# A change to a kernel

A Trainium2 kernel in raw Bass. Each change is traced through the code before it is run; then its result is given, and at the end why.

## The inputs

From the reference program:

~~~python
D_MODEL = 1024
BATCH = 1
SEQ = 256
DEPTH = 2
CHUNK = 64
D_MIX = D_MODEL
POOL_WINDOWS = (2, 4, 8, 16)
N_POOL_GROUPS = len(POOL_WINDOWS)
D_POOL = D_MIX // 4
POOL_GC = D_POOL // N_POOL_GROUPS
D_SGU = D_MIX // 2
SGU_HEADS = 4
SGU_HD = D_SGU // SGU_HEADS
SGU_BLOCK = 128
D_CONV = D_MIX - D_POOL - D_SGU
CONV_W = 3
D_IN = D_POOL + 2 * D_SGU + 3 * D_CONV
SPLITS = (D_POOL, D_POOL + D_SGU, D_POOL + 2 * D_SGU, D_POOL + 2 * D_SGU + D_CONV, D_POOL + 2 * D_SGU + 2 * D_CONV)
D_FF = (7 * D_MODEL) // 2
N_EXPERTS = 8
TOP_K = 2
N_DENSE = (DEPTH + 1) // 2
N_MOE = DEPTH // 2
EPS = 1e-6
Q_BLOCK = 128
D_MIX_2 = D_MODEL
N_HEADS = 8
QK_NOPE = 64
QK_ROPE = 32
QK_DIM = QK_NOPE + QK_ROPE
V_DIM = 64
Q_LORA = 384
KV_LORA = 256
ATTN_W = N_HEADS * V_DIM
CONV_W_2 = D_MIX_2 - ATTN_W
CONV_K = 31
D_FF_2 = 2816
ROPE_THETA = 10000.0
IN_COLS = Q_LORA + KV_LORA + QK_ROPE + 2 * CONV_W_2
_drawn_inputs = setup_inputs
def setup_inputs(seed=0):
    out = dict(first_inputs(seed))
    for name, value in second_inputs(seed + 1).items():
        if name != "x":
            out[name + "_2"] = value
    return out
def setup_inputs(seed=0):
    import zlib
    import numpy as np
    out = dict(_drawn_inputs(seed))
    spreads = {}
    factors = {'sgu_ln_b': 2.846,
     'router_b': 3.614,
     'ffn1_norm_2': 4.349,
     'mix_norm_2': 4.208,
     'q_latent_norm_2': 8.0,
     'kv_latent_norm_2': 8.0,
     'q_norm_2': 8.0,
     'k_norm_2': 8.0,
     'conv_ln_g_2': 4.111,
     'conv_ln_b_2': 4.411,
     'ffn2_norm_2': 5.109}
    for name, (base, spread) in spreads.items():
        noise = np.random.default_rng([zlib.crc32(name.encode()), seed]).standard_normal(out[name].shape)
        drawn = base * np.exp(spread * noise) if base else spread * noise
        out[name] = __import__('jax').numpy.asarray(drawn.astype(out[name].dtype))
    for name, factor in factors.items():
        out[name] = (out[name] * factor).astype(out[name].dtype)
    return out
~~~

## The kernel

This version passes the check below. Parts that the changes do not touch are left out, as marked.

~~~python
from contextlib import ExitStack
import numpy as np
import concourse.bass as bass
from concourse import mybir
F32 = mybir.dt.float32
F32R = mybir.dt.float32r
I32 = mybir.dt.int32
ACT = mybir.ActivationFunctionType
ALU = mybir.AluOpType
AX = mybir.AxisListType.X
P = 128
T = 256
TT = T // P
D = 1024
KD = D // P
F1 = 3584
F2 = 2816
FW = 256
NE = 8
PIECE = KD * FW
RING = 6
HRING = 3
# ... lines 23 to 25 left out
PAD = 16
# ... lines 27 to 36 left out
STEPS1 = F1 // FW
STEPS2 = F2 // FW
# ... lines 39 to 45 left out
MIX2_SIZES = (KD * FW,) * 6 + (KD * 160, 2 * D, 2 * NH * QK, NH * QK) + (2 * D,) * 4
# ... lines 47 to 52 left out
def plan():
    stages = []
    at = dict(B=0, S=0, M=0, W=0, F=0)
    def stage(kind, layer, pieces, steps=0, **more):
# ... lines 57 to 59 left out
        at["M"] += kind != "post"
        at["W"] += kind not in ("post", "moe")
        at["F"] += steps if kind in ("ffn1", "ffn2a", "ffn2b") else 0
    for l in range(2):
        stage("mix1", l, MIX1_PIECES)
        if l == 0:
            stage("ffn1", 0, 3 * STEPS1, STEPS1, n=STEPS1)
        else:
            stage("moe", 0, 3 * STEPS1 * NE, STEPS1 * NE, n=STEPS1)
    stage("post", 0, 0)
    for l in range(2):
        stage("ffn2a", l, 3 * STEPS2, STEPS2, n=STEPS2)
        stage("mix2", l, MIX2_PIECES)
# ... lines 73 to 75 left out
def build(nc, A, rope, out):
    stages = plan()
    with ExitStack() as ctx:
# ... lines 79 to 82 left out
        raw = sb("raw", [P, RING, PIECE])
        lo = nc.alloc_sbuf_tensor_at("lo", [P, RING, PIECE], F32R, offset=nc.sbuf_base - 4 * RING * PIECE)
        hi = sb("hi", [P, HRING, PIECE], F32R)
        x = sb("x", [P, TT, D])
        xn = sb("xn", [P, TT, D])
        xhl = sb("xhl", [P, KD, 2 * T], F32R)
        xh, xl = xhl[:, :, 0:T], xhl[:, :, T:2 * T]
# ... lines 90 to 99 left out
        before = sb("before", [P, P])
# ... lines 101 to 117 left out
        routw = sb("routw", [P, KD, NE])
        rwh = sb("rwh", [P, KD, NE], F32R)
        rwl = sb("rwl", [P, KD, NE], F32R)
# ... lines 121 to 164 left out
        apad = s1("apad", [P, 2, PAD + T])
        w2 = s1("w2", [P, 2, PAD + T])
        w4 = s1("w4", [P, 2, PAD + T])
        w8 = s1("w8", [P, 2, PAD + T])
        w16 = s1("w16", [P, 2, PAD + T])
# ... lines 170 to 188 left out
        xT = nc.alloc_sbuf_tensor_at("xT", [P, KD, T], F32, offset=base)
# ... lines 190 to 212 left out
        bank = [banks[:, i, :] for i in range(8)]
# ... lines 214 to 218 left out
        class Ring:
            def __init__(self, tag):
                self.raw_full = [sem(f"{tag}raw_full{s}") for s in range(RING)]
                self.hi_done = sem(f"{tag}hi_done")
                self.lo_done = sem(f"{tag}lo_done")
                self.multiplied = sem(f"{tag}multiplied")
# ... lines 225 to 239 left out
        main = Ring("")
# ... lines 241 to 259 left out
        xl_done = sem("xl_done")
# ... lines 261 to 274 left out
        def gain_of(st):
# ... lines 276 to 278 left out
            if st["kind"] == "moe":
                return A["norm2_g"][1]
            return A[{"mix1": "norm1_g", "ffn1": "norm2_g", "ffn2a": "ffn1_norm_2", "mix2": "mix_norm_2",
                      "ffn2b": "ffn2_norm_2"}[st["kind"]]][l]
        whole_at = [st["B"] + m for st in stages if st["kind"] == "mix2" for m in MIX2_WHOLE]
        def split_no(S, c):
            return c - sum(w < c for w in whole_at) if S is main else c
        def hslot(S, c):
            return split_no(S, c) % HRING
# ... lines 288 to 298 left out
        for st in real:
            put(3, ("gain", st["M"]), gain_of(st), KD)
        for p in posts[:2]:
            put(3, ("post", p["layer"]), gain_of(p), KD)
        for l in range(2):
            put(0, ("group", l), A["group_g"][l], KD)
            put(0, ("cw", l), A["conv_w"][l].rearrange("a c -> (a c)"), CW * 2)
            put(0, ("cb", l), A["conv_b_2"][l], 4)
            put(0, ("clg", l), A["conv_ln_g_2"][l], 4)
            put(0, ("clb", l), A["conv_ln_b_2"][l], 4)
            put(0, ("ql", l), A["q_latent_norm_2"][l], QL // P)
            put(0, ("kvl", l), A["kv_latent_norm_2"][l], KVL // P)
            put(0, ("sb", l), A["sgu_b"][l].rearrange("h i -> (h i)"), SH)
            put(1 + l, ("cw2", l), A["conv_w_2"][l].rearrange("a c -> (a c)"), CK * 4)
        def col(name, i, n=1):
            tile, at = where[name]
            return chan[:, tile, at + i:at + i + n]
        def after(st):
            return next((n for n in stages[st["Q"] + 1:] if n["kind"] != "post"), None)
        def weights_of(st):
            l = st["layer"]
            if st["kind"] == "ffn1":
                return A["ffn_w_gate"], A["ffn_w_up"], A["ffn_w_down"]
# ... lines 322 to 328 stand in the diff
        Y_BANKS = (4, 0, 1, 5)
        def by_group(s):
            return s[:, 8:14].rearrange("p (t g) -> p t g", t=2)
        def bank_end(c, n):
            return min(n, c // 2 * 2 + 2)
        def whole(b):
            return b[:, :].rearrange("p (s t) -> p s t", s=2)
        def both(b):
            return banks[:, b:b + 2, 0:T]
        def rbc_over(n):
            return rbc[:, :].unsqueeze(1).to_broadcast([P, n, T])
        def turned_h():
            return bank[TURNED_H][:, 0:2 * P].rearrange("p (s t) -> p s t", s=2)
        SPILL = dict(kind="moe", layer=0, n=STEPS1, B=RING, S=1)
        def sp_load(sp, S, c, i, src, n):
            if not isinstance(i, int) or c >= RING:
                sp.wait_ge(S.multiplied, c - RING + 1 + 6 * i)
            sp.dma_start(raw[:, c % RING, 0:n], src).then_inc(S.raw_full[c % RING], 16)
# ... lines 347 to 357 left out
        def sp_ffn(sp, S, st, wg, wu, wd, e=0):
# ... lines 359 to 376 left out
        def _(sp):
            for st in stages:
                k, l = st["kind"], st["layer"]
                if k == "mix1":
                    for m in range(MIX1_PIECES):
                        sp_load(sp, main, st["B"] + m, 0, A["mix1_pieces"][l, m], PIECE)
                elif k == "mix2":
# ... lines 384 to 388 left out
                elif k == "moe":
# ... lines 390 to 399 left out
                elif k in ("ffn1", "ffn2a", "ffn2b"):
# ... lines 401 to 406 left out
        def act_hi(act, S, c, i, n=PIECE):
            act.wait_ge(S.raw_full[c % RING], 16 * (c // RING + 1 + i))
            if not isinstance(i, int) or c >= HRING:
                act.wait_ge(S.multiplied, split_back(S, c, HRING) + 1 + 6 * i)
            nc.scalar.copy(hi[:, hslot(S, c), 0:n], raw[:, c % RING, 0:n]).then_inc(S.hi_done, 1)
        def act_silu(act, S, c, i, t):
            act.wait_ge(S.multiplied, c + 1 + 6 * i)
            act.wait_ge(S.hf_done, t)
            nc.scalar.activation(sg[:, 0, :], bank[GATE][:, 0:FW], ACT.Silu).then_inc(S.sg_done, 1)
        def act_round_h(act, S, c, i, t, turned0=0):
            act.wait_ge(S.multiplied, c + 1 + 6 * i)
# ... lines 418 to 428 left out
        def act_ffn(act, st):
            B, n, S0, F0 = st["B"], st["n"], st["S"], st["F"]
            def gate(j, c, i):
                act.wait_ge(main.multiplied, c + 1 + 6 * i)
# ... lines 433 to 437 left out
            def up(j, c, i):
                act.wait_ge(main.multiplied, c + 1 + 6 * i)
# ... lines 440 to 445 left out
            def step(j, m, q):
                gate(j, gate_at(B, m), q)
                up(j, gate_at(B, m) + 1, q)
                act.wait_ge(main.multiplied, rows_at(B, m - 1) + 1 + 6 * q)
# ... lines 450 to 455 left out
            if after(st):
# ... lines 457 to 459 left out
        def last_steps(act, st, step, round_h, gate, up):
            B, n = st["B"], st["n"]
            def of(j, m, q):
# ... lines 463 to 466 left out
                act.wait_ge(main.multiplied, gate_at(B, m) + 2)
                act.wait_ge(gsum_made, st["F"] + j + 1)
                nc.scalar.copy(part[:, :, :], banks[:, UP2:UP2 + 2, T:2 * T]).then_inc(part_done, 1)
                act.wait_ge(main.multiplied, rows_at(B, m - 1) + 1)
                round_h(j)
            return of
        def act_norm(act, st):
            M, post = st["M"], post_before(st)
            nc.scalar.preload_act_table(ACT.Sqrt)
            for k in range(KD):
                act.wait_ge(turned, 4 * M + k // 2 + 1)
                nc.scalar.activation(xh[:, k, :], bank[TURN[k // 2]][:, k % 2 * T:(k % 2 + 1) * T], ACT.Copy,
                                     scale=col(("gain", M), k)).then_inc(xh_done, 1)
            for t in range(TT):
                if M:
                    act.wait_ge(x_done, 4 * M)
# ... lines 483 to 486 left out
            if post:
                for t in range(TT):
                    act.wait_ge(ev("xg_done"), TT * post["layer"] + t + 1)
                    act.wait_ge(ssq_done, TT * M + t + 1)
# ... lines 491 to 494 left out
            act.wait_ge(var_done, M + 1)
# ... lines 496 to 507 left out
        def act_gathered(act, S, e, halves=(0, 1)):
            for b in halves:
                act.wait_ge(S.gathered, 4 * e + b + 1)
                nc.scalar.copy(xh[:, 4 * b:4 * b + 4, 0:P],
                               bank[4 + b][:, :].rearrange("p (k s) -> p k s", k=4)).then_inc(S.gh_done, 1)
        def act_experts(act, S, st):
# ... lines 514 to 520 left out
            def expert(e, last):
# ... lines 522 to 539 left out
                act.wait_ge(S.multiplied, B + 3 * n + 6 * i0)
# ... lines 541 to 552 left out
        def act_mix1(act, st):
# ... lines 554 to 556 left out
            act.wait_ge(main.multiplied, B + 4)
            act.wait_ge(rt_done, st["M"] + 1)
# ... lines 559 to 581 left out
            for i in range(2):
                act.wait_ge(main.multiplied, B + 7 + i)
# ... lines 584 to 590 left out
            turned_y(lambda k: xh[:, k, :], MIDDLE, 2)
            act_hi(act, main, B + 11, 0)
        def act_mix2(act, st):
# ... lines 594 to 596 left out
            act.wait_ge(xl_done, 8 * (st["M"] + 1))
            for k in range(KD):
                nc.scalar.activation(xT[:, k, :], bank[TURN[k // 2]][:, k % 2 * T:(k % 2 + 1) * T], ACT.Copy,
                                     scale=col(("gain", st["M"]), k)).then_inc(ev("xT_done"), 1)
# ... lines 601 to 614 left out
            act.wait_ge(main.multiplied, B + 5)
# ... lines 616 to 619 left out
            act.wait_ge(main.multiplied, B + 6)
# ... lines 621 to 625 left out
            act.wait_ge(main.multiplied, B + 7)
# ... lines 627 to 637 left out
            for n, (h, t) in enumerate(HALVES):
                if n < 3:
                    act.wait_ge(ev("qkv_mm"), 6 * l + n + 1)
                else:
                    act.wait_ge(main.multiplied, B + 8)
# ... lines 643 to 655 left out
            for n, (h, t) in enumerate(HALVES):
                if n < 3:
                    act.wait_ge(ev("qkv_mm"), 6 * l + 4 + n)
                else:
                    act.wait_ge(main.multiplied, B + 10)
# ... lines 661 to 693 left out
            for b in range(2):
                act.wait_ge(ev("cat_turned"), 4 * l + b + 1)
                nc.scalar.copy(xh[:, 2 * b:2 * b + 2, :], bank[b][:, :].rearrange(
# ... lines 697 to 700 left out
            for b in range(2):
# ... lines 702 to 707 left out
                nc.scalar.copy(xh[:, 4 + 2 * b:6 + 2 * b, :], acc[:, 2 * b:2 * b + 2, :]).then_inc(ev("cath_out"), 1)
            act_hi(act, main, B + 13, 0)
        @block.scalar
        def _(act):
# ... lines 712 to 717 left out
            for st in real:
# ... lines 719 to 722 left out
                if k == "mix1":
                    act_mix1(act, st)
                elif k == "mix2":
                    act_mix2(act, st)
                elif k == "moe":
# ... lines 728 to 742 left out
                        act.nop()
                    act.end_ifs()
                else:
                    act_ffn(act, st)
                if after(st) and k not in ("ffn1", "ffn2a", "ffn2b"):
                    act_ahead(act, after(st))
            act_last_norm(act)
        def pe_cols(pe, S, c, i, bk, w, free=()):
            pe.wait_ge(S.lo_done, split_no(S, c) + 1 + 6 * i)
            for s, v in free:
                pe.wait_ge(s, v)
            r, hr = c % RING, hslot(S, c)
            for s in range(2):
                o = bank[bk][:, s * w:(s + 1) * w]
                for k in range(KD):
                    a = k * FW + s * P
                    pe.matmul(o, hi[:, hr, a:a + P], xh[:, k, 0:w], start=(k == 0), stop=False)
# ... lines 760 to 765 stand in the diff
            for t in range(nt):
                o = bank[bk[t]][:, t * stride:t * stride + cn]
                for n, k in enumerate(ks):
                    wgt = slice(n * row + c0, n * row + c0 + cn)
                    tk = slice(t * P, t * P + P)
                    pe.matmul(o, xh[:, x0 + k, tk], hi[:, hr, wgt], start=(first and n == 0), stop=False)
                    pe.matmul(o, xh[:, x0 + k, tk], lo[:, r, wgt], start=False, stop=False)
                    mm = pe.matmul(o, xl[:, x0 + k, tk], hi[:, hr, wgt], start=False, stop=(last and n == len(ks) - 1))
            return mm
        def pe_cols2(pe, c, i, b, blocks=(0, 1)):
            r, hr = c % RING, hslot(main, c)
            for s in blocks:
                for k in range(KD):
                    a = k * FW + s * P
                    pe.matmul(bank[b + s][:, :], hi[:, hr, a:a + P], xhl[:, k, :], start=(k == 0), stop=False,
                              skip_group_check=True)
                    mm = pe.matmul(bank[b + s][:, 0:T], lo[:, r, a:a + P], xhl[:, k, 0:T], start=False,
                                   stop=(k == KD - 1), skip_group_check=True)
            return mm
        def pe_turn_x(pe, M, half):
            if M:
                pe.wait_ge(x_done, 4 * (M - 1) + 2 * half + 2)
            for k in range(4 * half, 4 * half + 4):
                for t in range(TT):
                    mm = pe.transpose(bank[TURN[k // 2]][:, k % 2 * T + t * P:k % 2 * T + t * P + P],
                                      x[:, t, k * P:k * P + P], ident[:, :])
                if k % 2:
                    mm.then_inc(turned, 1)
        def pe_last_rows(pe, st, c, ah, al):
            pe.wait_ge(main.lo_done, split_no(main, c) + 1)
            r, hr = c % RING, hslot(main, c)
            nxt = after(st)
            for n, (h, t) in enumerate(((0, 0), (0, 1), (1, 0), (1, 1))):
                if n == 3 and nxt:
                    pe_turn_x(pe, nxt["M"], 0)
                tk = slice(t * P, t * P + P)
                for s in range(2):
                    wgt = slice(s * D + h * 512, s * D + h * 512 + 512)
                    for a, w in ((ah, hi[:, hr]), (ah, lo[:, r]), (al, hi[:, hr])):
# ... lines 805 to 812 stand in the diff
            for t in range(TT):
                mm = pe.transpose(bank[R_BANK][:, t * P:t * P + P], rb[:, t, :], ident[:, :])
            mm.then_inc(rb_turned, 1)
        def pe_rows(pe, S, c, i, ah, al, nt, first=False, last=False):
            pe.wait_ge(S.lo_done, split_no(S, c) + 1 + 6 * i)
            r, hr = c % RING, hslot(S, c)
            for s in range(2):
                for t in range(nt):
                    tk = slice(t * P, t * P + P)
                    for h in range(2):
                        o = bank[DOWN[2 * t + h]][:, :]
                        wgt = slice(s * D + h * 512, s * D + h * 512 + 512)
                        pe.matmul(o, ah[:, s, tk], hi[:, hr, wgt], start=(first and s == 0), stop=False,
                                  skip_group_check=True)
                        pe.matmul(o, ah[:, s, tk], lo[:, r, wgt], start=False, stop=False, skip_group_check=True)
                    for h in range(2):
                        o = bank[DOWN[2 * t + h]][:, :]
                        wgt = slice(s * D + h * 512, s * D + h * 512 + 512)
                        mm = pe.matmul(o, al[:, s, tk], hi[:, hr, wgt], start=False, stop=(last and s == 1),
                                       skip_group_check=True)
            return mm.then_inc(S.multiplied, 1)
        def open_down(pe, nb):
            for b in range(nb):
                pe.matmul(bank[DOWN[b]][:, :], zeros[:, 0:P], zeros[:, :], start=True, stop=False,
                          skip_group_check=True)
        def pe_gate(pe, S, c, i, t):
            pe_by_token(pe, S, c, i, GATE, [(S.sg_done, t)]).then_inc(S.multiplied, 1)
        def pe_up(pe, S, c, i, t):
            pe_by_token(pe, S, c, i, UP, [(S.hf_done, t)]).then_inc(S.multiplied, 1)
        def pe_by_token(pe, S, c, i, bk, free):
            pe.wait_ge(S.lo_done, split_no(S, c) + 1 + 6 * i)
            for s, v in free:
                pe.wait_ge(s, v)
            return pe_toks(pe, S, c, (bk,), FW, nt=1)
# ... lines 847 to 856 left out
                pe_turn_h(pe, S, S0 + j - 1)
                pe_up(pe, S, gate_at(B, m) + 1, i0 + q, S0 + j)
                pe.wait_ge(S.hl_done, S0 + j)
                pe_rows(pe, S, rows_at(B, m - 1), i0 + q, hh, hl, 1)
            return step
        def pe_ffn(pe, st):
            B, n, S0, F0, M = st["B"], st["n"], st["S"], st["F"], st["M"]
            def step(j, m, q):
                g, u, d = gate_at(B, m), gate_at(B, m) + 1, rows_at(B, m - 1)
                pe.wait_ge(main.lo_done, split_no(main, g) + 1 + 6 * q)
                pe.wait_ge(gsum_made, F0 + j)
                pe_cols2(pe, g, q, GATE2).then_inc(main.multiplied, 1)
                pe.wait_ge(main.lo_done, split_no(main, u) + 1 + 6 * q)
                pe.wait_ge(usum_made, F0 + j)
                pe_cols2(pe, u, q, UP2).then_inc(main.multiplied, 1)
                pe.wait_ge(main.hl_done, S0 + j)
                pe_rows(pe, main, d, q, hh, hl, TT)
# ... lines 874 to 879 stand in the diff
                    pe.matmul(bank[GATE2 + s][:, :], hi[:, hr, a:a + P], xhl[:, k, :], start=(k == 0), stop=False,
                              skip_group_check=True)
                    mm = pe.matmul(bank[GATE2 + s][:, 0:T], lo[:, r, a:a + P], xhl[:, k, 0:T], start=False,
                                   stop=(k == KD - 1), skip_group_check=True)
            mm.then_inc(main.multiplied, 1)
            pe.wait_ge(main.lo_done, split_no(main, B + 1) + 1)
            pe_cols2(pe, B + 1, 0, UP2, (0,))
            pe_turn_r(pe, st)
            pe_cols2(pe, B + 1, 0, UP2, (1,)).then_inc(main.multiplied, 1)
            pe.wait_ge(rbc_done, sum(s["kind"] != "moe" for s in real[:M]) + 1)
            open_down(pe, 4)
            in_steps(pe, n, step)
            pe.wait_ge(main.hl_done, S0 + n)
            pe_last_rows(pe, st, B + 3 * n - 1, hh, hl)
        def pe_turn(pe, src, banks, chunks, signal):
            for k in chunks:
                for t in range(TT):
# ... lines 897 to 956 left out
                    pe_gather(pe, S, e + 1, S0 + n - 1)
                pe.wait_ge(S.hl_done, S0 + n)
                pe_rows(pe, S, B + 3 * n - 1, i0, hh, hl, 1, last=True)
                if not last:
                    begin(B + 3 * n, i0, e + 1)
                pe.wait_ge(S.yl_done, 2 * e + 2)
                if last:
                    for b in range(4):
                        spread(e, b)
                else:
                    step1(e + 1, before=e)
            begin(B, 0, 0)
            step1(0)
            with pe.Fori(0, NE - 1) as e:
                expert(e, False)
            expert(NE - 1, True)
        def pe_mix1(pe, st):
# ... lines 974 to 980 stand in the diff
                        pe.wait_ge(ev("y_raw"), 2 * l + 1)
                    pe.wait_ge(main.lo_done, split_no(main, n) + 1)
                    pe_toks(pe, main, n, (bk, bk), FW).then_inc(main.multiplied, 1)
                if m == 0:
                    pe_turn_r(pe, st)
                if m == 2:
                    pe.wait_ge(ev("pool_in"), l + 1)
                    pe.wait_ge(ev("poolw_in"), 64)
                    for t in range(TT):
                        for c in range(2):
                            mm = pe.matmul(bank[6][:, t * 256 + c * P:t * 256 + c * P + P], dT[:, c, t * P:t * P + P],
                                           poolw[:, l, c, :], start=True, stop=True)
                    mm.then_inc(ev("pool_out"), 1)
                if m == 3:
                    pe.wait_ge(ev("conv_in"), l + 1)
                    for t in range(TT):
                        for c in range(2):
# ... lines 998 to 1008 left out
                mm.then_inc(ev("sgu_out"), 1)
            pe.wait_ge(ev("yl_out"), 8 * l + 4)
            pe_rows(pe, main, B + 8, 0, yah[:, 0:2, :], yal[:, 0:2, :], TT, first=True)
            pe.wait_ge(ev("y_ready"), 2 * (l + 1))
            pe_turn(pe, y1, Y_BANKS, MIDDLE, ev("y_turned"))
            pe_rows(pe, main, B + 9, 0, yah[:, 2:4, :], yal[:, 2:4, :], TT)
            pe.wait_ge(ev("yl_out"), 8 * (l + 1))
            pe_rows(pe, main, B + 10, 0, xh[:, 2:4, :], xl[:, 2:4, :], TT)
            pe_last_rows(pe, st, B + 11, xh[:, 4:6, :], xl[:, 4:6, :])
        def pe_raw_wait(pe, c):
            pe.wait_ge(main.raw_full[c % RING], 16 * (c // RING + 1))
        def pe_whole_cols(pe, c, row, a0, n, out):
            for k in range(KD):
                mm = pe.matmul(out, raw[:, c % RING, k * row + a0:k * row + a0 + n], xT[:, k, :], start=(k == 0),
                               stop=(k == KD - 1))
            return mm
        def pe_mix2(pe, st):
            B, l = st["B"], st["layer"]
# ... lines 1027 to 1035 stand in the diff
                    mm = pe_whole_cols(pe, B + m, FW, s * P, P, bank[b][:, s * T:s * T + T])
                mm.then_inc(main.multiplied, 1)
            pe_raw_wait(pe, B + 6)
            pe_whole_cols(pe, B + 6, 160, 0, P, bank[7][:, 0:T])
            pe_whole_cols(pe, B + 6, 160, P, ROPE, bank[7][0:ROPE, T:2 * T]).then_inc(main.multiplied, 1)
            pe_raw_wait(pe, B + 7)
            pe.wait_ge(ev("lat_out"), 11 * l + 2)
            pe.wait_ge(ev("gate_out"), 8 * (l + 1))
            r = (B + 7) % RING
            for n, (h, t) in enumerate(HALVES):
                for k in range(2):
                    mm = pe.matmul(bank[KV_BANKS[t][h]][:, :], latT[:, 3 + k, t * P:t * P + P],
                                   raw[:, r, k * D + h * 512:k * D + h * 512 + 512], start=(k == 0), stop=(k == 1))
                mm.then_inc(ev("qkv_mm") if n < 3 else main.multiplied, 1)
                if n == 1:
                    pe.wait_ge(ev("lat_out"), 11 * (l + 1))
                    for g, cs in enumerate(((0, 1, 2), (3, 4))):
                        for u in range(TT):
# ... lines 1054 to 1065 left out
            for n, (h, t) in enumerate(HALVES):
                for k in range(3):
                    at = (k * NH * QK if k < 2 else 0) + h * 4 * QK
                    mm = pe.matmul(bank[Q_BANKS[t][h]][:, 0:4 * QK], latT[:, k, t * P:t * P + P],
                                   raw[:, (B + (8 if k < 2 else 9)) % RING, at:at + 4 * QK], start=(k == 0), stop=(k == 2))
                    if n == 3 and k >= 1:
                        mm.then_inc(main.multiplied, 1)
# ... lines 1073 to 1091 left out
            for i in range(NH + 2):
                if i < NH:
# ... lines 1094 to 1099 left out
                    pe.matmul(b[:, 0:P], qkT[0:QK, h, 0:P], qkT[0:QK, NH + h, 0:P], start=True, stop=False,
                              skip_group_check=True)
                    pe.matmul(b[:, 64:P], early[0:1, :], never[0:1, :], start=False, stop=True, skip_group_check=True)
                    pe.matmul(b[:, P:3 * P], qkT[0:QK, h, P:T], qkT[0:QK, NH + h, :], start=False, stop=False,
                              skip_group_check=True)
                    pe.matmul(b[:, P + 192:3 * P], early[0:1, :], never[0:1, :], start=False, stop=True,
                              skip_group_check=True).then_inc(ev("score_out"), 1)
# ... lines 1107 to 1132 left out
            pe_rows(pe, main, B + 10, 0, xh[:, 0:2, :], xl[:, 0:2, :], TT, first=True)
            pe.wait_ge(ev("c_ready"), l + 1)
            pe_turn(pe, xn, (None, None, 0, 1), range(4, 8), ev("cat_turned"))
            pe_rows(pe, main, B + 11, 0, xh[:, 2:4, :], xl[:, 2:4, :], TT)
            pe.wait_ge(ev("catl_out"), 4 * l + 4)
            pe_rows(pe, main, B + 12, 0, xh[:, 4:6, :], xl[:, 4:6, :], TT)
            pe_last_rows(pe, st, B + 13, xh[:, 6:8, :], xl[:, 6:8, :])
        def pe_router(pe):
            pe.wait_ge(ev("rwl_out"), 1)
            for t in range(TT):
                for k in range(KD):
                    for n, (a, b) in enumerate(((xh, rwh), (xh, rwl), (xl, rwh), (xl, rwl))):
                        mm = pe.matmul(bank[6][:, t * NE:t * NE + NE], a[:, k, t * P:t * P + P], b[:, k, :],
                                       start=(k == 0 and n == 0), stop=(k == KD - 1 and n == 3))
# ... lines 1147 to 1156 left out
            pe.wait_ge(ev("odd_rows_in"), 16 * len(staged[1::2]))
            for tile, n in enumerate(used):
                pe.transpose(bank[0][:, tile * P:tile * P + n], stage_rows[0:n, tile, :],
                             ident[0:n, 0:n]).then_inc(ev("chan_turned"), 1)
            pe.wait_ge(ev("ws_in"), 16)
            for l in range(2):
                for h in range(SH):
                    mm = pe.transpose(bank[(3, 1)[l]][:, h * P:h * P + P], stage_ws[:, l, h, :], ident[:, :])
                mm.then_inc(ev("ws_turned"), 1)
            pe.wait_ge(ev("const_pool"), N_POOL)
            pe.wait_ge(ev("const_vec"), N_VEC)
        @block.tensor
        def _(pe):
            pe.wait_ge(ev("ident_out"), 1)
            for t in range(TT):
                pe.wait_ge(x_loaded[t], 16)
            pe_turn_x(pe, 0, 0)
            pe_turn_x(pe, 0, 1)
# ... lines 1175 to 1181 stand in the diff
                elif k == "mix2":
                    pe_mix2(pe, st)
                elif k == "moe":
                    pe_router(pe)
                    pe.wait_ge(ev("h2l_out"), 2)
                    pe_experts(pe, main, st)
                    pe.wait_ge(ev("spill_known"), 1)
                    flag = pe.value_load(spill[0:1, 0:1])
                    with pe.If(flag > 0):
                        pe.wait_ge(main.added, 4 * NE + 1)
                        pe.wait_ge(ev("spill_set"), 1)
                        pe_experts(pe, again, SPILL)
                        pe.wait_ge(again.added, 4 * NE + 1)
# ... lines 1195 to 1201 stand in the diff
        def _(pool):
            g = nc.gpsimd
            n = 0
            def link(ins):
                nonlocal n
                n += 1
                ins.then_inc(pchain, 1)
                pool.wait_ge(pchain, n)
            def load_gain(q):
                pool.dma_start(gains[:, :], wide_gains[q].partition_broadcast(P)).then_inc(gain_in, 16)
            link(g.memset(ident[:], 0.0))
            g.affine_select(out=ident[:], in_=ident[:], compare_op=ALU.not_equal, fill=1.0, base=0,
                            pattern=[[-1, P]], channel_multiplier=1).then_inc(ev("ident_out"), 1)
            for tile, at, rows, ap in staged[1::2]:
                pool.dma_start(stage_rows[at:at + rows, tile, :], ap).then_inc(ev("odd_rows_in"), 16)
            pool.dma_start(stage_ws[:], A["sgu_w"].rearrange("l h i j -> i l h j")).then_inc(ev("ws_in"), 16)
            link(g.memset(ones[:], 1.0))
# ... lines 1219 to 1255 left out
        def _(dve):
            v = nc.vector
            count = [0]
            def note(ins):
                count[0] += 1
                ins.then_inc(chain, 1)
# ... lines 1262 to 1270 left out
            def lo_piece(S, c, i, n=PIECE):
                dve.wait_ge(S.hi_done, split_no(S, c) + 1 + 6 * i)
                v.tensor_tensor(lo[:, c % RING, 0:n], raw[:, c % RING, 0:n], hi[:, hslot(S, c), 0:n].bitcast(F32),
                                ALU.subtract).then_inc(S.lo_done, 1)
            def hidden(S, c, i, t):
                dve.wait_ge(S.sg_done, t + 1)
                dve.wait_ge(S.multiplied, c + 1 + 6 * i)
                dve.wait_ge(S.hl_done, t)
                v.tensor_tensor(hf[:, 0, :], sg[:, 0, :], bank[UP][:, 0:FW], ALU.mult).then_inc(S.hf_done, 1)
# ... lines 1280 to 1283 left out
            def step_of(S, st, e):
                B, S0, i0 = st["B"], st["S"] + st["n"] * e, st["n"] // 2 * e
                def step(j, m, q):
                    lo_piece(S, gate_at(B, m), i0 + q)
                    hidden(S, gate_at(B, m - 1) + 1, i0 + q, S0 + j - 1)
                    lo_piece(S, gate_at(B, m) + 1, i0 + q)
                    lo_piece(S, rows_at(B, m - 1), i0 + q)
                    rest_h(S, S0 + j - 1)
                return step
            def ffn(st):
                B, n, S0, F0 = st["B"], st["n"], st["S"], st["F"]
                def gate(j):
# ... lines 1296 to 1298 left out
                    v.tensor_tensor(gsum[:, :, :], gsum[:, :, :], rbc_over(2), ALU.mult).then_inc(gsum_done, 1)
                def scale(j):
                    dve.wait_ge(main.sg_done, S0 + j + 1)
                    v.tensor_tensor(sg[:, :, :], sg[:, :, :], rbc_over(2), ALU.mult).then_inc(sg_scaled, 1)
# ... lines 1303 to 1313 left out
                def step(j, m, q):
# ... lines 1315 to 1317 left out
                    lo_piece(main, c + 3, q)
                    scale(j)
                    up(j)
                    if not last or after(st):
                        lo_piece(main, c + 4, q)
                    rest(j)
                    if not last:
                        lo_piece(main, rows_at(B, m - 1) + 3, q)
                lo_piece(main, B + 2, 0)
                gate(0)
                lo_piece(main, B + 3, 0)
                scale(0)
                up(0)
                lo_piece(main, B + 4, 0)
                rest(0)
                in_steps(dve, n, step)
            def turned_rest_x(M, chunks):
                for k in chunks:
                    dve.wait_ge(xh_done, 8 * M + bank_end(k, KD))
                    v.scalar_tensor_tensor(xl[:, k, :], bank[TURN[k // 2]][:, k % 2 * T:(k % 2 + 1) * T],
                                           col(("gain", M), k), xh[:, k, :].bitcast(F32), ALU.mult,
                                           ALU.subtract).then_inc(xl_done, 1)
            def join(st, factor, end):
                nxt = after(st)
                for n, (h, t) in enumerate(((0, 0), (0, 1), (1, 0), (1, 1))):
                    if n == 3:
                        if nxt:
                            turned_rest_x(nxt["M"], range(4))
                        dve.wait_ge(main.multiplied, end)
# ... lines 1347 to 1351 left out
                if nxt:
                    turned_rest_x(nxt["M"], range(4, 8))
                    lo_piece(main, nxt["B"] + 1, 0)
            def norm(st):
                M, post = st["M"], post_before(st)
                if post:
                    dve.wait_ge(gain_in, 16 * (post["layer"] + 2))
                    dve.wait_ge(x_done, 4 * M)
                    for t in range(TT):
                        v.tensor_tensor(xn[:, t, :], x[:, t, :], gains[:, :], ALU.mult).then_inc(ev("xg_done"), 1)
                dve.wait_ge(ssq_done, TT * M + TT)
# ... lines 1363 to 1372 left out
                dve.wait_ge(std_done, M + 1)
# ... lines 1374 to 1379 left out
                if st["kind"] == "moe":
                    return
                n = sum(s["kind"] != "moe" for s in real[:M])
# ... lines 1383 to 1390 left out
                v.tensor_copy(rbc[:, :], bank[R_BANK][:, 0:T]).then_inc(rbc_done, 1)
                dve.wait_ge(rbc_done, n + 1)
            def last_norm():
                M = len(real)
                dve.wait_ge(ssq_done, TT * M + TT)
                v.tensor_scalar(var[:, 0:2], ssq[:, 0:2], 1.0 / D, EPS, ALU.mult, ALU.add).then_inc(var_done, 1)
                dve.wait_ge(std_done, M + 1)
                link(v.reciprocal(rstd[:, 0:2], std[:, 0:2]))
                dve.wait_ge(gain_in, 64)
                for t in range(TT):
                    v.scalar_tensor_tensor(x[:, t, :], x[:, t, :], rstd[:, t:t + 1], gains[:, :], ALU.mult,
                                           ALU.mult).then_inc(ev("out_ready"), 1)
            def turned_rest(dst, src, gain, high, signal):
                v.scalar_tensor_tensor(dst, src, gain, high.bitcast(F32), ALU.mult, ALU.subtract).then_inc(signal, 1)
            def mix1(st):
                B, l = st["B"], st["layer"]
                note(v.memset(apad[:, :, 0:PAD], 0.0))
                link(v.memset(zpad[:, :, 0:CW - 1], 0.0))
# ... lines 1409 to 1415 stand in the diff
                link(v.tensor_tensor(w2[:, :, 1:N], apad[:, :, 1:N], apad[:, :, 0:N - 1], ALU.add))
                link(v.tensor_tensor(w4[:, :, 3:N], w2[:, :, 3:N], w2[:, :, 1:N - 2], ALU.add))
                link(v.tensor_tensor(w8[:, 1, 7:N], w4[:, 1, 7:N], w4[:, 1, 3:N - 4], ALU.add))
                link(v.tensor_tensor(w16[:, 1, 15:N], w8[:, 1, 15:N], w8[:, 1, 7:N - 8], ALU.add))
                for g, wsum in enumerate((w2, w4, w8, w16)):
                    pr, c = slice(g % 2 * 64, g % 2 * 64 + 64), g // 2
                    note(v.tensor_tensor(dT[pr, c, :], wsum[pr, c, PAD:N], invc[pr, c, :], ALU.mult))
                settle()
                v.tensor_tensor(dT[:, :, :], dT[:, :, :], apad[:, :, PAD:N], ALU.subtract).then_inc(ev("pool_in"), 1)
                lo_piece(main, B + 4, 0)
                dve.wait_ge(main.multiplied, B + 3)
                link(v.tensor_tensor(gcT[:, :, :], bank[7][:, :].rearrange("p (c t) -> p c t", c=2),
                                     rbc2[:, :].unsqueeze(1).to_broadcast([P, 2, T]), ALU.mult))
                link(v.tensor_tensor(zpad[:, :, CW - 1:], gcT[:, :, :], bank[2][:, :].rearrange(
                    "p (c t) -> p c t", c=2), ALU.mult))
                for c in range(2):
                    note(v.tensor_scalar(zc[:, c, :], zpad[:, c, 0:T], col(("cw", l), c), None, ALU.mult))
                settle()
# ... lines 1434 to 1440 left out
                lo_piece(main, B + 5, 0)
# ... lines 1442 to 1453 left out
                lo_piece(main, B + 6, 0)
# ... lines 1455 to 1473 left out
                dve.wait_ge(main.multiplied, B + 6)
# ... lines 1475 to 1484 left out
                lo_piece(main, B + 7, 0)
# ... lines 1486 to 1499 left out
                lo_piece(main, B + 8, 0)
                lo_piece(main, B + 9, 0)
# ... lines 1502 to 1509 left out
                lo_piece(main, B + 10, 0)
                rest_y(lambda k: xl[:, k, :], lambda k: xh[:, k, :], MIDDLE, 4)
                lo_piece(main, B + 11, 0)
                lo_piece(main, B + MIX1_PIECES, 0)
# ... lines 1514 to 1574 left out
            def gathered_rest(S, e):
                for b in range(2):
                    dve.wait_ge(S.gathered, 4 * e + b + 3)
                    v.tensor_copy(xl[:, 4 * b:4 * b + 4, 0:P], bank[(6, 4)[b]][:, :].rearrange(
                        "p (k s) -> p k s", k=4)).then_inc(S.gl_done, 1)
            def experts(S, st, pass_):
# ... lines 1581 to 1583 left out
                if S is again:
                    lo_piece(S, B, 0)
                    lo_piece(S, B + 1, 0)
# ... lines 1587 to 1592 left out
                def expert(e, last):
# ... lines 1594 to 1604 left out
                    lo_piece(S, B + 3 * n - 1, i0)
                    if not last:
                        lo_piece(S, B + 3 * n, i0)
                    rest_h(S, S0 + n - 1)
                    if not last:
                        gathered_rest(S, e + 1)
                        lo_piece(S, B + 3 * n + 1, i0)
# ... lines 1612 to 1620 left out
                    lo_piece(S, gate_at(B, 1), i1)
                    hidden(S, B + 1, i1, S0 + n)
                    lo_piece(S, gate_at(B, 1) + 1, i1)
                    for b in range(3):
                        add(e, b)
                    lo_piece(S, rows_at(B, 0), i1)
# ... lines 1627 to 1631 left out
            def mix2(st):
# ... lines 1633 to 1637 left out
                lo_piece(main, B + 2, 0)
# ... lines 1639 to 1658 left out
                def gated(c):
                    dve.wait_ge(main.multiplied, B + c + 1)
# ... lines 1661 to 1669 left out
                lo_piece(main, B + 3, 0)
# ... lines 1671 to 1759 left out
                for h in range(NH):
# ... lines 1761 to 1768 left out
                    if h in (2, 4):
                        lo_piece(main, B + 10 + (h == 4), 0)
# ... lines 1771 to 1780 left out
                def cat_rest(b, src, to):
                    v.tensor_tensor(xl[:, to:to + 2, :], src, xh[:, to:to + 2, :].bitcast(F32),
# ... lines 1783 to 1800 left out
                lo_piece(main, B + 12, 0)
# ... lines 1802 to 1804 left out
                lo_piece(main, B + 13, 0)
                lo_piece(main, B + MIX2_PIECES, 0)
                join(st, 1.0, B + MIX2_PIECES)
            def constants():
                v.memset(zeros[:].bitcast(F32), 0.0).then_inc(ev("const_vec"), 1)
                for s, n in ((again.hi_done, RING), (again.lo_done, RING), (again.multiplied, RING),
# ... lines 1811 to 1813 left out
                for s in range(RING):
# ... lines 1815 to 1829 left out
                for st in real:
                    if post_before(st):
                        a, b = col(("gain", st["M"]), 0, KD), col(("post", post_before(st)["layer"]), 0, KD)
# ... lines 1833 to 1840 left out
            for s in range(2):
                lo_piece(main, s, 0)
            constants()
            turned_rest_x(0, range(KD))
            for st in real:
                k = st["kind"]
                norm(st)
                if k == "mix1":
                    mix1(st)
                elif k == "mix2":
                    mix2(st)
                elif k == "moe":
                    router(st)
                    experts(main, st, 0)
                    flag = dve.value_load(spill[0:1, 0:1])
                    with dve.If(flag > 0):
                        experts(again, SPILL, 1)
# ... lines 1858 to 1865 stand in the diff
                    join(st, 1.0 if k == "ffn1" else 0.5, st["B"] + 3 * st["n"])
            last_norm()
N_SMALL = 8
N_POOL = 4
N_VEC = 2
NAMES = [
    "x", "norm1_g", "w_in", "pool_w", "pool_scale", "sgu_ln_g", "sgu_ln_b", "sgu_w", "sgu_b", "conv_w", "group_g",
    "w_out", "norm2_g", "ffn_w_gate", "ffn_w_up", "ffn_w_down", "router_w", "router_b", "moe_w_gate", "moe_w_up",
    "moe_w_down", "final_g", "ffn1_norm_2", "ffn1_w_gate_2", "ffn1_w_up_2", "ffn1_w_down_2", "mix_norm_2",
    "w_in_2", "q_latent_norm_2", "w_uq_2", "kv_latent_norm_2", "w_ukv_2", "q_norm_2", "k_norm_2", "conv_w_2",
    "conv_b_2", "conv_ln_g_2", "conv_ln_b_2", "w_out_2", "ffn2_norm_2", "ffn2_w_gate_2", "ffn2_w_up_2",
    "ffn2_w_down_2", "post_norm_2",
]
def by_cols(w, c0, n):
    return w[:, c0:c0 + n].reshape(-1, P, n).transpose(1, 0, 2).reshape(P, -1)
def by_picks(w, cols):
    return by_cols(np.concatenate([w[:, c:c + n] for c, n in cols], axis=1), 0, sum(n for _, n in cols))
def by_rows(w, r0, n):
    return w[r0:r0 + n].reshape(-1, P, w.shape[1]).transpose(1, 0, 2).reshape(P, -1)
def gate_pieces(w):
    return np.stack([by_cols(w, c, FW) for c in range(0, w.shape[1], FW)])
def down_pieces(w):
    return np.stack([by_rows(w, r, FW) for r in range(0, w.shape[0], FW)])
def laid_out(inputs):
    a = {name: np.asarray(inputs[name]) for name in NAMES}
    mix1 = [[by_cols(a["w_in"][l], c, FW) for c in MIX1_COLS] + [by_rows(a["w_out"][l], r, FW) for r in MIX1_ROWS]
            for l in range(2)]
    mix2 = [[by_picks(a["w_in_2"][l], cols) for cols in MIX2_COLS]
            + [by_rows(a["w_ukv_2"][l], 0, 256), by_rows(a["w_uq_2"][l], 0, 256), by_rows(a["w_uq_2"][l], 256, 128)]
            + [by_rows(a["w_out_2"][l], r, FW) for r in range(0, D, FW)] for l in range(2)]
    a["mix1_pieces"] = np.stack([np.stack(p) for p in mix1])
    a["mix2_pieces"] = np.stack([np.concatenate([p.reshape(-1) for p in ps]) for ps in mix2])
# ... lines 1898 to 1918 left out
~~~

## The check

Each version is built for the chip and then run in the instruction-level simulator with its race detector on. The run must end, and the outputs must be finite and agree with the reference within bounds. A version can fail by a data race, a semaphore race, a deadlock, NaN or inf, wrong values, a read of memory that it has not written, or a refusal by the build. The simulator fills memory that was never written with NaN and refuses most reads of bytes that still belong to an earlier tile. The race detector takes semaphore waits and drains, with what follows from them, as order. Queue order serves between TensorE's matmuls and transposes, except in the row-tile case below; on another engine it does not order a compute instruction's write after an earlier compute instruction's read, whatever the distance. It also counts as data races, when nothing orders them, two engines on one PSUM bank and 32-partition quadrant, reads included; two matmuls from different row tiles of one tiling mode into one bank and quadrant; and two Pool instructions in which different Q7 cores both read or both write the same 16 partitions, the cores being counted from each operand's start partition. A wait on an engine's compute instruction covers its earlier compute instructions. Most reads of SBUF or PSUM bytes last written under another tensor's name are refused, padding included.

## Change 1, to the kernel above

~~~diff
--- before.py
+++ after.py
@@ -322,7 +322,7 @@
             w = "ffn1" if st["kind"] == "ffn2a" else "ffn2"
             return A[f"{w}_w_gate_2"][l], A[f"{w}_w_up_2"][l], A[f"{w}_w_down_2"][l]
         HALVES = ((0, 0), (0, 1), (1, 0), (1, 1))
-        MIX1_BANKS = (6, 7, 2, 3, 0, 1, 6, 7)
+        MIX1_BANKS = (1, 7, 2, 3, 0, 1, 6, 7)
         EDGES, MIDDLE = (0, 1, 6, 7), (2, 3, 4, 5)
         KV_BANKS = ((0, 2), (1, 3))
         Q_BANKS = ((4, 6), (5, 7))
@@ -760,6 +760,21 @@
                     pe.matmul(o, hi[:, hr, a:a + P], xl[:, k, 0:w], start=False, stop=False)
                     mm = pe.matmul(o, lo[:, r, a:a + P], xh[:, k, 0:w], start=False, stop=(k == KD - 1))
             return mm
+        def pe_cols_first(pe, st, c, bk):
+            M, r, hr = st["M"], c % RING, hslot(main, c)
+            pe.wait_ge(main.lo_done, split_no(main, c) + 1)
+            for k in range(KD):
+                if k == 2 and M:
+                    pe_turn_x(pe, M, 1)
+                pe.wait_ge(xl_done, 8 * M + k + 1)
+                for s in range(2):
+                    o, a = bank[bk][:, s * T:(s + 1) * T], k * FW + s * P
+                    pe.matmul(o, hi[:, hr, a:a + P], xh[:, k, :], start=(k == 0 and s == 0), stop=False,
+                              skip_group_check=True)
+                    pe.matmul(o, hi[:, hr, a:a + P], xl[:, k, :], start=False, stop=False, skip_group_check=True)
+                    mm = pe.matmul(o, lo[:, r, a:a + P], xh[:, k, :], start=False, stop=(k == KD - 1),
+                                   skip_group_check=True)
+            return mm
         def pe_toks(pe, S, c, bk, cn, ks=range(KD), x0=0, out0=0, stride=256, first=True, last=True, c0=0, row=None,
                     nt=TT):
             r, hr, row = c % RING, hslot(S, c), row or cn
@@ -805,8 +820,6 @@
                         mm = pe.matmul(bank[DOWN[2 * t + h]][:, :], a[:, s, tk], w[:, wgt], start=False,
                                        stop=(s == 1 and a is al), skip_group_check=True)
                 mm.then_inc(down_part if n < 3 else main.multiplied, 1)
-            if nxt:
-                pe_turn_x(pe, nxt["M"], 1)
         def pe_turn_r(pe, st):
             n = sum(s["kind"] != "moe" for s in real[:st["M"]])
             pe.wait_ge(rb_done, n + 1)
@@ -874,6 +887,8 @@
             pe.wait_ge(main.lo_done, split_no(main, B) + 1)
             r, hr = B % RING, hslot(main, B)
             for k in range(KD):
+                if k == 2:
+                    pe_turn_x(pe, M, 1)
                 pe.wait_ge(xl_done, 8 * M + k + 1)
                 for s in range(2):
                     a = k * FW + s * P
@@ -974,7 +989,9 @@
             B, l = st["B"], st["layer"]
             for m in range(8):
                 n, bk = B + m, MIX1_BANKS[m]
-                if m < 3:
+                if m == 0:
+                    pe_cols_first(pe, st, n, bk).then_inc(main.multiplied, 1)
+                elif m < 3:
                     pe_cols(pe, main, n, 0, bk, T).then_inc(main.multiplied, 1)
                 else:
                     if m == 6:
@@ -1027,9 +1044,11 @@
             for m in range(4):
                 if m == 2:
                     pe.wait_ge(ev("xT_done"), 8 * (l + 1))
-                pe_cols(pe, main, B + m, 0, m, T).then_inc(main.multiplied, 1)
                 if m == 0:
+                    pe_cols_first(pe, st, B, 0).then_inc(main.multiplied, 1)
                     pe_turn_r(pe, st)
+                else:
+                    pe_cols(pe, main, B + m, 0, m, T).then_inc(main.multiplied, 1)
             for m, b in ((4, 4), (5, 6)):
                 pe_raw_wait(pe, B + m)
                 for s in range(2):
@@ -1175,7 +1194,8 @@
             pe_constants(pe)
             for st in real:
                 k = st["kind"]
-                if k in ("mix1", "mix2", "moe"):
+                if k == "moe":
+                    pe_turn_x(pe, st["M"], 1)
                     pe.wait_ge(xl_done, 8 * (st["M"] + 1))
                 if k == "mix1":
                     pe_mix1(pe, st)
@@ -1195,7 +1215,6 @@
                         pe.nop()
                     pe.end_ifs()
                     pe_turn_x(pe, st["M"] + 1, 0)
-                    pe_turn_x(pe, st["M"] + 1, 1)
                 else:
                     pe_ffn(pe, st)
         @block.gpsimd
@@ -1409,7 +1428,7 @@
                 lo_piece(main, B + 2, 0)
                 lo_piece(main, B + 3, 0)
                 dve.wait_ge(main.multiplied, B + 1)
-                note(v.tensor_tensor(apad[:, :, PAD:], bank[6][:, :].rearrange("p (c t) -> p c t", c=2), rbc_over(2),
+                note(v.tensor_tensor(apad[:, :, PAD:], bank[1][:, :].rearrange("p (c t) -> p c t", c=2), rbc_over(2),
                                      ALU.mult))
                 link(v.tensor_tensor(rbc2[:, :], rbc[:, :], rbc[:, :], ALU.mult))
                 N = PAD + T
@@ -1858,8 +1877,8 @@
                         dve.nop()
                     dve.end_ifs()
                     mark(x_done, 4)
+                    lo_piece(main, after(st)["B"], 0)
                     turned_rest_x(st["M"] + 1, range(KD))
-                    lo_piece(main, after(st)["B"], 0)
                     lo_piece(main, after(st)["B"] + 1, 0)
                 else:
                     ffn(st)
~~~

### Trace

1. The hunks, in order.
 - `MIX1_BANKS[0]` goes from 6 to 1.
 - New `pe_cols_first` accumulates two 256-column halves of one bank, k outermost, waiting `xl_done` per k and calling `pe_turn_x(pe, M, 1)` at k=2 when M>0.
 - `pe_last_rows` loses `pe_turn_x(nxt["M"], 1)`.
 - `pe_ffn` gains that call at k=2, before the `xl_done` wait.
 - Piece 0 of `pe_mix1` and `pe_mix2` uses `pe_cols_first` (banks 1 and 0).
 - The PE loop keeps the full `xl_done` wait only for moe, with the half-1 turn before it.
 - The half-1 turn after moe goes away.
 - DVE reads `apad` from bank 1.
 - DVE after moe does `lo_piece(B)` before `turned_rest_x`.

2. Is every half-1 turn still made exactly once, in the order that `turned` expects? M=0: both halves before the loop, and `if k == 2 and M` skips. Each ffn has M≥1 and turns at k=2. Mix1 of layer 1 and both mix2 turn in `pe_cols_first`. Moe turns in the loop; the stage after moe is ffn2a, which turns in `pe_ffn`. Half 0 precedes half 1 each time, so `turned` still reaches 4M+2, then 4M+4.

3. Can the later turn deadlock, say at M=1 (mix1 to ffn1)? PE emits half 0 at n==3, giving `turned` 4+2=6. ACT makes xh 0..3, so `xh_done` is 12. DVE in `join` runs `turned_rest_x(nxt["M"], range(4))`, so `xl_done` is 12, then waits `main.multiplied` at `end`, which PE signals at the close of `pe_last_rows` without depending on half 1. The fourth `x_done` follows. PE then needs `lo_done` for next B, `xl_done` 9 and 10 for k=0,1, and `x_done` 4*(0)+2+2=4 at k=2. All come before DVE waits for xh 4..7. It remains to place `lo_piece` of next B.

4. In mix1 and mix2 `lo_piece(main, B + MIX1_PIECES, 0)` or its mix2 form precedes the `join`; the mix1 call to `join` itself is not shown, though the mix2 one follows at once. In ffn, `lo_piece(main, c + 4, q)` runs in the last step under `after(st)`. The pattern B+2, B+3, B+4, then c+3, c+4 and rows+3 makes c+3 the last row piece, B+3n-1, and c+4 the next stage's B. Its hi needs only older pieces multiplied and ACT makes it before `act_norm`. `lo_piece(nxt["B"] + 1)` stays after `turned_rest_x(range(4, 8))`; PE wants it only after piece 0. No cycle.

5. After moe, `turned_rest_x(st["M"] + 1, range(KD))` needs `xh_done` for k=4..7, thus half 1, which PE emits only after `lo_done` for B. With the old order DVE would wait on PE and PE on DVE. The last hunk puts `lo_piece(main, after(st)["B"], 0)` first; its hi comes from `act_ahead`, before the next `act_norm`. PE at k=0,1 then gets xl 0,1 from half 0. This closes the cycle that the move would create.

6. Which banks may piece 0 write while TURN banks are still live? The TURN, DOWN and GATE2 values are left out. The code constrains them: constants transpose into banks 0, 3 and 1 after both initial turns, with no wait for xh or xl, so TURN avoids 0, 1 and 3. Mix2 wrote banks 0 and 1 while ACT still read TURN for xT, which agrees. The middle turns of mix1 and `cat_turned` use 0 and 1 while DOWN accumulates, so DOWN avoids them too. Banks 1 and 0 are thus clear of the unfinished `DOWN[3]` and of every turn. Bank 6 may be a TURN bank, which explains the change. GATE2 was already written at k=0 with later turns unread, so it is apart from TURN, and as an ffn pair it is apart from DOWN.

7. Does the early k=0,1 work meet old readers of bank 0 or 1? In ffn, the gate sums are consumed before `hl_done`, which PE awaits before `pe_last_rows`. In mix1, the middle halves are read by `rest_y` before `lo_piece(B + 11)`, which PE awaits. In mix2, cat work precedes `lo_piece(B + 13)`. Those waits cover the readers shown. Half 1 itself writes only after `x_done` 4M, so `DOWN[3]` has been read.

8. Bank 1 in mix1 serves m=0 and again m=5 (`MIX1_BANKS[5]` is 1). Could m=5 overwrite before `apad` is read? DVE reads `bank[1]` after `multiplied` B+1, and issues `lo_piece(main, B + 5, 0)` later; PE waits `lo_done` for B+5, which covers the read. m=2 also waits `pool_in`, which follows `apad`. Bank 6 receives the pool product after `pool_in` and after all eight xl, so old turn reads are over.

9. First stage, M=0: bank 1 held the layer-1 `ws` transposes. PE waits `xl_done` 1; DVE ran `constants()` before `turned_rest_x(0, ...)`, and its `xh_done` wait covers ACT's earlier work. The lines that copy bank 1 out are left out; a copy placed in the set-up is ordered. A copy later than that would be exposed, since the old first write was m=5, but nothing printed puts it there.

10. Accumulation bits: `start` is set only for k=0, s=0. The Trainium skill's PSUM page says that `first_mm` clears the whole 2 KiB bank on the written quadrants. So s=1 at k=0 finds clear bits and overwrites, then adds. Starting s=1 as well would have cleared s=0's bits, and the code avoids that. Transposes at k=2 go to other banks. Products are hi·xh, hi·xl and lo·xh, the same as in `pe_cols`; T=256 columns per half fill the 512 fp32 exactly.

11. Operands: DVE writes xl[0..3] before `x_done`, while the last rows read xh/xl from 4 upward (4:6 or 6:8). ACT writes xh 4..7 only after half 1, now later on PE than the last rows. Half 0 reads x columns 0..511 while the last join writes x from 512. Reads of x by half 1 still precede any norm write, through `turned`, `xh_done` and DVE's own waits. R_BANK is turned after piece 0, and stays where it was.

12. Weighing: dependencies, banks, bits and counts close on printed lines. The riskiest new access is piece 0 writing bank 1 (or 0) before `x_done` 4M; the disjointness of banks and the `hl_done`/`lo_done` waits close it, and the m=5 reuse closes on `lo_piece(main, B + 5, 0)`. The residue is the unseen `ws` copy out of bank 1. A pass is forecast.

Verdict before the run: it passes the check (chance of passing: 82 in 100).

### Result

The version passed the check. It also gave the right result on a Trainium2 chip.

## Why change 1 passed

A near version deadlocked:

~~~text
DeadlockException: Deadlock detected!
simulate(): machine quiescent with 19 timeline(s) still parked — deadlock:
  core 0 I-10617: parked on SemWait { wait: SyncWait { sync_type: semaphore, id: 193, ant_name: Some("xg_done"), wait_mode: sem_ge_imm, wait_value: Some(2), wait_reg: None }, receive_overhead_ns: 8 }
  core 0 I-12023: parked on SemWait { wait: SyncWait { sync_type: semaphore, id: 166, ant_name: Some("xh_done"), wait_mode: sem_ge_imm, wait_value: Some(38), wait_reg: None }, receive_overhead_ns: 7 }
[cut]
~~~

From that version to this one:

~~~diff
--- before.py
+++ after.py
@@ -1878,6 +1878,6 @@
                     dve.end_ifs()
                     mark(x_done, 4)
+                    lo_piece(main, after(st)["B"], 0)
                     turned_rest_x(st["M"] + 1, range(KD))
-                    lo_piece(main, after(st)["B"], 0)
                     lo_piece(main, after(st)["B"] + 1, 0)
                 else:
~~~

For every stage after the first except moe, the change moves the second half of the x turns into the matmuls of the first weight piece, behind PE's wait for that piece's lo. After moe, PE now makes only `pe_turn_x(pe, st["M"] + 1, 0)`. The other half is issued inside `pe_ffn` under `if k == 2`, after `pe.wait_ge(main.lo_done, split_no(main, B) + 1)`.

DVE's `turned_rest_x(st["M"] + 1, range(KD))` needs that half. At k=4 it waits for `xh_done` of 8·4 + 6 = 38, since the stage after moe has M=4 and `bank_end(4, KD)` is 6. So `lo_piece(main, after(st)["B"], 0)` has to stand before it, as it does here.

The near version has those two lines in the other order, and its message shows the wait `xh_done` at 38. DVE waits for ACT's xh of k=4, ACT for `turned`, PE for `lo_done` of piece B, and that piece lies behind DVE's wait. The `xg_done` wait for 2 is likely a consequence, because `norm` increments it later on DVE.

The rule is in the code: program order on DVE against the `lo_done` wait on PE, which is not new but now stands before the second half of the turns. Before the change both halves were turned before `pe_ffn`, so the old DVE order was safe. In the other stages `join` reaches `turned_rest_x(nxt["M"], range(4, 8))` only after piece B's lo.

The trace in hindsight. The forecast was right. Step 5 decided it: it named the cycle that the moved turn would create after moe, and the last hunk's order as what closes it. The near version's wait on `xh_done` 38 is that cycle's k=4. Step 5 places the hi of piece B through `act_ahead`, whose body is left out, and step 4 has ACT make it before `act_norm`, on lines that are not all printed. Step 6 infers TURN, DOWN and GATE2 from other code, and step 9 leaves the copy out of bank 1 unseen. The pass settles those doubts for the simulator's checks; the chip gave the right result in its own run.

To carry over. When a producer on one engine is moved behind a wait on another engine, check in every calling path that the awaited signal is issued before the other engine waits for that producer; here the path after moe needed its own reordering.
